# A change to a kernel

A Trainium2 kernel in Tile. Each change is traced through the code before it is run; then its result is given, and at the end why.

## The reference

~~~python
import numpy as np
def setup_inputs():
    batch, m, k, n = 16, 512, 512, 512
    return {
        "a": np.random.randn(batch, k, m).astype(np.float32),
        "b": np.random.randn(batch, n, k).astype(np.float32),
    }
def reference(a: np.ndarray, b: np.ndarray) -> np.ndarray:
    return np.matmul(a.transpose(0, 2, 1), b.transpose(0, 2, 1)).astype(np.float32)
import numpy as _np_drawn
_drawn = setup_inputs
def setup_inputs():
    _np_drawn.random.seed(27415084)
    return _drawn()
~~~

## The kernel

This version passes the check below.

~~~python
from contextlib import ExitStack
import concourse.bass as bass
import concourse.tile as tile
from concourse import bass_utils, mybir
from concourse.masks import make_identity
from concourse._compat import with_exitstack
@with_exitstack
def kernel_body(
    ctx: ExitStack,
    tc: tile.TileContext,
    a: bass.AP,
    b: bass.AP,
    out: bass.AP,
):
    nc = tc.nc
    P = 128
    B, K, M = a.shape
    _, N, _ = b.shape
    KO = K // P
    KJ = KO // 2
    MO = M // P
    NO = N // P
    assert B % 2 == 0 and B > 8
    f32 = mybir.dt.float32
    cdt = mybir.dt.bfloat16
    a_v = a.rearrange("b (ki ko) m -> b ki ko m", ko=KO)
    b_v = b.rearrange("b (ni no) k -> b ni no k", no=NO)
    out_v = out.rearrange("b (mi mo) n -> b mi mo n", mo=MO)
    LOADS = 4
    OUTS = 5
    LAG = 3
    TAIL = 3
    H = B // 2
    STORED = H - (H - OUTS) + 1
    stored = tc.alloc_semaphore("stored")
    all_stored = nc.sync.alloc_register("all_stored")
    with tc.tile_critical():
        sb = lambda name, shape, dt: ctx.enter_context(nc.sbuf_tensor(name, shape, dt))
        ps = lambda name, shape, dt: ctx.enter_context(nc.psum_tensor(name, shape, dt))
        sem = tc.alloc_semaphore
        a_sb = [sb(f"a_sb{s}", [P, KO, M], f32) for s in range(LOADS)]
        b_sb = [sb(f"b_sb{s}", [P, NO, K], f32) for s in range(LOADS)]
        o_sb = [sb(f"o_sb{s}", [P, 2, MO, N], f32) for s in range(OUTS)]
        a_bf = [sb(f"a_bf{s}", [P, KO, M], cdt) for s in range(2)]
        b_bf = [sb(f"b_bf{s}", [P, NO, K], cdt) for s in range(2)]
        bt_sb = [sb(f"bt_sb{s}", [P, KJ, N], f32) for s in range(2)]
        identity = sb("identity", [P, P], f32)
        bt_ps = [ps(f"bt_ps{s}", [P, KJ, NO, P], f32) for s in range(2)]
        o_ps = [ps(f"o_ps{s}", [P, MO // 2, N], f32) for s in range(2)]
        a_in = [sem(f"a_in{s}") for s in range(LOADS)]
        b_in = [sem(f"b_in{s}") for s in range(LOADS)]
        o_out = [sem(f"o_out{s}") for s in range(OUTS)]
        turned = sem("turned")
        summed = sem("summed")
        last_go = sem("last_go")
        id_go = sem("id_go")
        bc_go = sem("bc_go")
        bt_go = sem("bt_go")
        ac_go = sem("ac_go")
        od_go = sem("od_go")
        oa_go = sem("oa_go")
        def store(eng, j, part=slice(0, 2)):
            eng.dma_start(
                out_v[2 * j + part.start:2 * j + part.stop].rearrange("b p mo n -> p b mo n"),
                o_sb[j % OUTS][:, part],
            ).then_inc(o_out[j % OUTS] if j + OUTS < H else stored, 16)
        def run_sp(sp):
            for i in range(B):
                s, use = i % LOADS, i // LOADS
                if use:
                    sp.wait_ge(turned, i - LOADS + 1)
                sp.dma_start(b_sb[s][:], b_v[i]).then_inc(b_in[s], 16)
                if use:
                    sp.wait_ge(summed, MO * (i - LOADS) + 1)
                if i % 2 == 0 and i // 2 >= OUTS:
                    sp.wait_ge(o_out[i // 2 % OUTS], 16 * (i // 2 // OUTS))
                sp.dma_start(a_sb[s][:], a_v[i]).then_inc(a_in[s], 16)
            for j in range(H - TAIL, H - 1):
                sp.wait_ge(summed, MO * (2 * j + 2) + 3)
                store(sp, j)
            sp.wait_ge(summed, MO * (B - 1) + 3)
            store(sp, H - 1, slice(0, 1))
            sp.wait_ge(last_go, 3)
            store(sp, H - 1, slice(1, 2))
            sp.reg_mov(all_stored, 16 * STORED)
        def run_pool(pool):
            pool.sem_inc(od_go, 1)
            pool.sem_inc(oa_go, 1)
            pool.memset(identity[:], 0.0).then_inc(id_go, 1)
            pool.wait_ge(id_go, 1)
            pool.affine_select(
                out=identity[:],
                in_=identity[:],
                compare_op=mybir.AluOpType.not_equal,
                fill=1.0,
                base=0,
                pattern=[[-1, P]],
                channel_multiplier=1,
            ).then_inc(id_go, 1)
        def cast_a(eng, i, part, n):
            s = i % LOADS
            eng.wait_ge(a_in[s], 16 * (i // LOADS + 1))
            copy = eng.copy if eng is nc.scalar else eng.tensor_copy
            copy(a_bf[i % 2][:, part, :], a_sb[s][:, part, :]).then_inc(ac_go, n)
        def copy_out(eng, i, rm, go):
            q = rm if isinstance(rm, int) else rm.stop - 1
            eng.wait_ge(summed, MO * i + q + 1)
            copy = eng.copy if eng is nc.scalar else eng.tensor_copy
            h = q // 2
            p = rm - 2 * h if isinstance(rm, int) else slice(None)
            copy(o_sb[i // 2 % OUTS][:, i % 2, rm, :], o_ps[h][:, p, :]).then_inc(go, 1)
        def run_dve(dve):
            def cast_b(i, n=1):
                dve.wait_ge(b_in[i % LOADS], 16 * (i // LOADS + 1))
                dve.tensor_copy(b_bf[i % 2][:], b_sb[i % LOADS][:]).then_inc(bc_go, n)
            def turn(i):
                dve.wait_ge(turned, i + 1)
                dve.tensor_copy(
                    bt_sb[i % 2][:].rearrange("p j (ni no) -> p j ni no", no=NO),
                    bt_ps[i % 2][:].rearrange("p j no ni -> p j ni no"),
                ).then_inc(bt_go, 1)
            cast_b(0)
            cast_b(1)
            turn(0)
            for i in range(B - 1):
                copy_out(dve, i, slice(0, 2), od_go)
                turn(i + 1)
                if i + 2 < B:
                    cast_b(i + 2, n=1 if i + 3 < B else 2)
            cast_a(dve, B - 1, slice(KO // 2, KO), 1)
            copy_out(dve, B - 1, slice(0, 2), last_go)
        def run_act(act):
            cast_a(act, 0, slice(None), 2)
            for i in range(B - 2):
                cast_a(act, i + 1, slice(None), 2)
                copy_out(act, i, slice(2, 4), oa_go)
                j, odd = divmod(i - LAG, 2)
                if odd and 0 <= j < H - TAIL:
                    store(act, j)
            cast_a(act, B - 1, slice(0, KO // 2), 1)
            copy_out(act, B - 2, slice(2, 4), oa_go)
            copy_out(act, B - 1, 2, last_go)
            copy_out(act, B - 1, 3, last_go)
        def run_pe(pe):
            def take(s, n=1):
                pe.wait_ge(s, n).then_inc(s, -n)
            def turn(x):
                take(bc_go)
                w = b_bf[x][:].bitcast(f32).rearrange("p no (pk j) -> p no j pk", j=KJ)
                for j in range(KJ):
                    for no in range(NO):
                        last = pe.transpose(bt_ps[x][:, j, no, :], w[:, no, j, :], identity[:])
                last.then_inc(turned, 1)
            def half(x, h):
                a_r = a_bf[x][:].rearrange("p rk (pm rm) -> p rk rm pm", rm=MO)
                bt_h = bt_sb[x][:].bitcast(cdt).rearrange("p j (n h) -> p j h n", h=2)
                if h == 0:
                    take(bt_go)
                    take(ac_go, 2)
                take((od_go, oa_go)[h])
                for q in range(2):
                    for rk in range(KO):
                        last = pe.matmul(
                            o_ps[h][:, q, :],
                            a_r[:, rk, 2 * h + q, :],
                            bt_h[:, rk // 2, rk % 2, :],
                            start=(rk == 0),
                            stop=(rk == KO - 1),
                        )
                    last.then_inc(summed, 1)
            pe.wait_ge(id_go, 2)
            turn(0)
            with pe.Fori(0, B // 2) as _i:
                half(0, 0)
                turn(1)
                half(0, 1)
                half(1, 0)
                half(1, 1)
                turn(0)
        run_sp(nc.sync)
        run_pool(nc.gpsimd)
        run_dve(nc.vector)
        run_act(nc.scalar)
        run_pe(nc.tensor)
    nc.sync.wait_ge(stored, nc.sync.snap(all_stored))
_INS = ['a', 'b']
_OUTS = [((16, 512, 512), 'float32')]
def kernel(**inputs):
    import numpy as _np
    import concourse.bacc as _bacc
    import concourse.tile as _tile
    from concourse import mybir as _mybir
    from concourse.bass_utils import run_bass_kernel_spmd as _run
    nc = _bacc.Bacc("TRN2", target_bir_lowering=False, num_devices=1)
    arrays, args = {}, []
    for name in _INS:
        a = _np.ascontiguousarray(inputs[name])
        if a.dtype.kind in "iu":
            a = a.astype(_np.int64)
        arrays[f"in_{name}_dram"] = a
        args.append(nc.dram_tensor(f"in_{name}_dram", a.shape, _mybir.dt.from_np(a.dtype), kind="ExternalInput").ap())
    for i, (shape, dtype) in enumerate(_OUTS):
        dt = _mybir.dt.from_np(_np.dtype(dtype))
        args.append(nc.dram_tensor(f"out_{i}_dram", shape, dt, kind="ExternalOutput").ap())
    with _tile.TileContext(nc) as tc:
        kernel_body(tc, *args)
    r = _run(nc, [arrays], core_ids=[0])
    got = tuple(r.results[0][f"out_{i}_dram"] for i in range(len(_OUTS)))
    return got[0]
~~~

## The check

Each version is built for the chip and then run in the instruction-level simulator with its race detector on. The run must end, and the outputs must be finite and agree with the reference within bounds. A version can fail by a data race, a semaphore race, a deadlock, NaN or inf, wrong values, a read of memory that it has not written, or a refusal by the build. The simulator fills memory that was never written with NaN and refuses most reads of bytes that still belong to an earlier tile. Tile gives a tile its slot at its first write; tiles of one tag take their slots in the order in which the code first writes them, while other ready work may be reordered; a deadlock over slots is found when the kernel is built.

## Change 1, to the kernel above

~~~diff
--- before.py
+++ after.py
@@ -19,14 +19,15 @@
     KO = K // P
     KJ = KO // 2
     MO = M // P
-    NO = N // P
+    NR = 2 * N // P
     assert B % 2 == 0 and B > 8
     f32 = mybir.dt.float32
     cdt = mybir.dt.bfloat16
     a_v = a.rearrange("b (ki ko) m -> b ki ko m", ko=KO)
-    b_v = b.rearrange("b (ni no) k -> b ni no k", no=NO)
+    b_v = b.rearrange("(p g) (ni r) k -> p (g ni) r k", g=2, r=NR)
     out_v = out.rearrange("b (mi mo) n -> b mi mo n", mo=MO)
     LOADS = 4
+    PAIRS = 3
     OUTS = 5
     LAG = 3
     TAIL = 3
@@ -39,16 +40,16 @@
         ps = lambda name, shape, dt: ctx.enter_context(nc.psum_tensor(name, shape, dt))
         sem = tc.alloc_semaphore
         a_sb = [sb(f"a_sb{s}", [P, KO, M], f32) for s in range(LOADS)]
-        b_sb = [sb(f"b_sb{s}", [P, NO, K], f32) for s in range(LOADS)]
+        b_sb = [sb(f"b_sb{s}", [P, NR, K], f32) for s in range(PAIRS)]
         o_sb = [sb(f"o_sb{s}", [P, 2, MO, N], f32) for s in range(OUTS)]
         a_bf = [sb(f"a_bf{s}", [P, KO, M], cdt) for s in range(2)]
-        b_bf = [sb(f"b_bf{s}", [P, NO, K], cdt) for s in range(2)]
+        b_bf = sb("b_bf", [P, NR, K], cdt)
         bt_sb = [sb(f"bt_sb{s}", [P, KJ, N], f32) for s in range(2)]
         identity = sb("identity", [P, P], f32)
-        bt_ps = [ps(f"bt_ps{s}", [P, KJ, NO, P], f32) for s in range(2)]
+        bt_ps = ps("bt_ps", [P, KJ, NR, P], f32)
         o_ps = [ps(f"o_ps{s}", [P, MO // 2, N], f32) for s in range(2)]
         a_in = [sem(f"a_in{s}") for s in range(LOADS)]
-        b_in = [sem(f"b_in{s}") for s in range(LOADS)]
+        b_in = [sem(f"b_in{s}") for s in range(PAIRS)]
         o_out = [sem(f"o_out{s}") for s in range(OUTS)]
         turned = sem("turned")
         summed = sem("summed")
@@ -66,10 +67,11 @@
             ).then_inc(o_out[j % OUTS] if j + OUTS < H else stored, 16)
         def run_sp(sp):
             for i in range(B):
+                for p in ([0] if i == 0 else [(i + 1) // 2] if i % 2 and i + 1 < B else []):
+                    if p >= PAIRS:
+                        sp.wait_ge(turned, p - PAIRS + 1)
+                    sp.dma_start(b_sb[p % PAIRS][:], b_v[p]).then_inc(b_in[p % PAIRS], 16)
                 s, use = i % LOADS, i // LOADS
-                if use:
-                    sp.wait_ge(turned, i - LOADS + 1)
-                sp.dma_start(b_sb[s][:], b_v[i]).then_inc(b_in[s], 16)
                 if use:
                     sp.wait_ge(summed, MO * (i - LOADS) + 1)
                 if i % 2 == 0 and i // 2 >= OUTS:
@@ -110,23 +112,31 @@
             p = rm - 2 * h if isinstance(rm, int) else slice(None)
             copy(o_sb[i // 2 % OUTS][:, i % 2, rm, :], o_ps[h][:, p, :]).then_inc(go, 1)
         def run_dve(dve):
-            def cast_b(i, n=1):
-                dve.wait_ge(b_in[i % LOADS], 16 * (i // LOADS + 1))
-                dve.tensor_copy(b_bf[i % 2][:], b_sb[i % LOADS][:]).then_inc(bc_go, n)
-            def turn(i):
-                dve.wait_ge(turned, i + 1)
+            def cast_b(p, h):
+                n = 3 if h and p + 1 == H else 1
+                r = slice(h * NR // 2, (h + 1) * NR // 2)
+                dve.wait_ge(b_in[p % PAIRS], 16 * (p // PAIRS + 1))
+                dve.tensor_copy(b_bf[:, r, :], b_sb[p % PAIRS][:, r, :]).then_inc(bc_go, n)
+            def turn(p, g):
+                dve.wait_ge(turned, p + 1)
                 dve.tensor_copy(
-                    bt_sb[i % 2][:].rearrange("p j (ni no) -> p j ni no", no=NO),
-                    bt_ps[i % 2][:].rearrange("p j no ni -> p j ni no"),
+                    bt_sb[g][:].rearrange("p j (ni r) -> p j ni r", r=NR),
+                    bt_ps[:].rearrange("p j r (g ni) -> p g j ni r", g=2)[:, g],
                 ).then_inc(bt_go, 1)
-            cast_b(0)
-            cast_b(1)
-            turn(0)
-            for i in range(B - 1):
-                copy_out(dve, i, slice(0, 2), od_go)
-                turn(i + 1)
-                if i + 2 < B:
-                    cast_b(i + 2, n=1 if i + 3 < B else 2)
+            cast_b(0, 0)
+            cast_b(0, 1)
+            turn(0, 0)
+            for p in range(H):
+                if p:
+                    dve.wait_ge(summed, MO * 2 * p)
+                turn(p, 1)
+                if p + 1 < H:
+                    cast_b(p + 1, 0)
+                copy_out(dve, 2 * p, slice(0, 2), od_go)
+                if p + 1 < H:
+                    cast_b(p + 1, 1)
+                    copy_out(dve, 2 * p + 1, slice(0, 2), od_go)
+                    turn(p + 1, 0)
             cast_a(dve, B - 1, slice(KO // 2, KO), 1)
             copy_out(dve, B - 1, slice(0, 2), last_go)
         def run_act(act):
@@ -144,18 +154,20 @@
         def run_pe(pe):
             def take(s, n=1):
                 pe.wait_ge(s, n).then_inc(s, -n)
-            def turn(x):
+            def turn(h):
                 take(bc_go)
-                w = b_bf[x][:].bitcast(f32).rearrange("p no (pk j) -> p no j pk", j=KJ)
+                w = b_bf[:].bitcast(f32).rearrange("p r (pk j) -> p r j pk", j=KJ)
                 for j in range(KJ):
-                    for no in range(NO):
-                        last = pe.transpose(bt_ps[x][:, j, no, :], w[:, no, j, :], identity[:])
-                last.then_inc(turned, 1)
+                    for r in range(h * NR // 2, (h + 1) * NR // 2):
+                        last = pe.transpose(bt_ps[:, j, r, :], w[:, r, j, :], identity[:])
+                if h:
+                    last.then_inc(turned, 1)
             def half(x, h):
                 a_r = a_bf[x][:].rearrange("p rk (pm rm) -> p rk rm pm", rm=MO)
                 bt_h = bt_sb[x][:].bitcast(cdt).rearrange("p j (n h) -> p j h n", h=2)
                 if h == 0:
-                    take(bt_go)
+                    if x == 0:
+                        take(bt_go)
                     take(ac_go, 2)
                 take((od_go, oa_go)[h])
                 for q in range(2):
@@ -170,13 +182,15 @@
                     last.then_inc(summed, 1)
             pe.wait_ge(id_go, 2)
             turn(0)
-            with pe.Fori(0, B // 2) as _i:
+            turn(1)
+            with pe.Fori(0, H) as _i:
                 half(0, 0)
+                half(0, 1)
+                take(bt_go)
+                turn(0)
+                half(1, 0)
                 turn(1)
-                half(0, 1)
-                half(1, 0)
                 half(1, 1)
-                turn(0)
         run_sp(nc.sync)
         run_pool(nc.gpsimd)
         run_dve(nc.vector)
~~~

### Trace

1. Hunks in order.
- `NO` becomes `NR = 2 * N // P` = 8. `b_v` becomes 8 pairs of [128, 8, 512]. `PAIRS = 3`.
- `b_sb` is three 16 KiB slots, `b_bf` one 8 KiB buffer, `bt_ps` one [128, 2, 8, 128] tensor, and `b_in` three semaphores.
- `run_sp` loads B by pair, guarded by `turned`.
- `run_dve` has `cast_b(p, h)`, `turn(p, g)`, a new `summed` wait and a new order.
- PE `turn(h)` does half the rows and increments `turned` only when h=1. `take(bt_go)` moves, and the loop order changes.

2. Space. SBUF per partition: a_sb 32, b_sb 48, o_sb 80, a_bf 8, b_bf 8, bt_sb 8, identity 0.5, so 184.5 KiB against about 208 usable. PSUM: bt_ps 2·8·128·4 = 8 KiB (4 banks) plus o_ps 8 KiB, exactly 16 KiB as before. One transpose output is 512 bytes. Rows 0..3 lie in banks 0 (j=0) and 2 (j=1), rows 4..7 in banks 1 and 3. No output crosses a bank.

3. Do the indices still spell the product? In `"(p g) (ni r) k -> p (g ni) r k"`, g steps 262144 elements and ni steps 8·512 = 4096 with count 64. 64·4096 = 262144, so (g ni) is one uniform partition step. Partition g·64+ni holds rows n = 8ni+r of batch 2p+g. The transpose gives `bt_ps[pk, j, r, g*64+ni]`. The DVE copy picks g and writes `bt_sb[g]` at (ni r), which is n. The f32 word is 2pk+j, so bf16 k = 4pk+2j+h. A has k = 4ki+rk, and `rk // 2, rk % 2` selects j and h. Both copy operands are [128, 2, 64, 8], with fp32 PSUM in and SBUF out. The values agree.

4. Is each B pair loaded once and its slot free? i=0 loads p=0, i=1 p=1, i=3 p=2, i=5 p=3 after `turned`≥1, i=7 p=4 after 2, and i=13 p=7 after 5. i=15 is excluded by `i + 1 < B`. Slot 0 at p=3 was read by `cast_b(0, 0)` and `cast_b(0, 1)`. PE took both bc_go counts before the transposes that raise `turned` to 1. In general pair p-3 raises it to p-2, the awaited value. `b_in` counts 16, 32, 48 per slot, with one load in flight per slot.

5. Does bc_go balance? Each `turn` takes one: 2 initially plus 16 in eight trips = 18. DVE gives 2 for each of pairs 0..6 = 14, then 1 and 3 for pair 7 (`p + 1 == H` with h=1), total 18. Trip 7 repeats pair 7's transposes from the unchanged `b_bf`. Within a pair the increments come from one in-order engine, so half 0's count is met first.

6. Can `cast_b(p+1, 0)` overwrite `b_bf` rows still being transposed? DVE has passed `dve.wait_ge(turned, p + 1)` in `turn`. That increment sits on the last transpose of `turn(1)`, and the skill's PSUM page states that MATMULs complete in program order, so rows of both halves have been read.

7. Can PE `turn(0)` overwrite `bt_ps` while DVE still reads it? Each DVE turn reads parts of all four banks. Per trip PE takes bt_go twice: in `half(0, 0)` for `turn(p, 0)`, and just before `turn(0)` for `turn(p, 1)`. At p=0 DVE may raise bt_go to 2 before PE takes any; the order on DVE still makes count one the g=0 copy, and the second take needs both. Both readers have therefore finished before banks 0 and 2 are written, and banks 1 and 3 follow later. The next DVE read waits `turned`≥p+2, raised after both halves. Total bt_go: 16 given, 16 taken. The bank-collision rule of the Trainium skill's PSUM page is met by these waits.

8. `bt_sb` reuse. `turn(p+1, 0)` writes `bt_sb[0]`, last read by `half(0, 1)`, which ends at `summed` 8p+4; the preceding `copy_out(2p+1)` waited for 8p+6. `turn(p, 1)` writes `bt_sb[1]`, last read by `half(1, 1)` of trip p-1, ending at 8p; the new `dve.wait_ge(summed, MO * 2 * p)` is exactly 8p. First reads: `half(0, 0)` follows take one and `half(1, 0)` follows take two. An off-by-one would show here, and none does.

9. Deadlock, first trip. DVE does casts 0/0 and 0/1; PE does turn(0), turn(1); DVE turn(0,0), turn(0,1), cast(1,0). PE half(0,0) sets `summed` 2, half(0,1) 4, and turn(0) has bc_go. DVE copy_out(0) gives od_go and cast(1,1). PE half(1,0) reaches 6, turn(1) gives `turned` 2, half(1,1) reaches 8. DVE copy_out(1) passes at 6, turn(1,0) passes at `turned` 2, and the wait for 8 passes. No PE step needs a DVE step behind a wait on that PE step.

10. SP against this. At i=9, p=5 waits `turned`≥3 (trip 1), and the A load waits `summed`≥21, batch 5 in trip 2, which needs the half cast of pair 3, loaded at i=5. For odd i the needed pair is (i-3)/2, loaded at i-4. At i=10 `o_out[0]` needs ACT's store 0 after `summed`≥20, whose inputs are loaded. No circle.

11. Last trip. p=7: wait 56, turn(7,1), no cast, copy_out(14) after 58 gives od_go. DVE then casts half of a[15] into `a_bf[1]`, last read by batch 13 (56), passed. ac_go gets 1 from ACT and 1 from DVE; batch 14's 2 were taken before `summed` 58. od_go: 1 + 15 copies = 16 takes. copy_out(15) waits 62 and feeds last_go; 3 arrive in all.

12. Output path. Slots of `o_sb`, the stores and their `summed` thresholds are unchanged. The threshold 63 for store 7's first part follows half(1,1)'s take of oa_go, so copies of batch 14 by both engines are done. No `NO` survives in the file.

13. Weighing. The riskiest new access is PE `turn(0)` writing the single `bt_ps` while both group copies read it; the `take(bt_go)` placed before it closes that. The `summed` wait closes `bt_sb[1]`. Nothing fails on the printed lines; the forecast is a pass, with a small remainder for a build rule.

Verdict before the run: it passes the check (chance of passing: 90 in 100).

### Result

The version passed the check.

## Why change 1 passed

A near version failed with a data race:

~~~text
RaceCondition: Single-core race (core 0)
READ(b_bf) without proper synchronization with prior op WRITE(b_bf) which is DVE instruction #43, but this READ is only synchronized with DVE instructions through #42.
Prior Instruction I-208 : DVE TensorCopy out=[dt.bfloat16@b_bf_set+2048:[[4096, 128], [1, 2048]]] in=[dt.float32@b_sb1_set+2048:[[4096, 128], [1, 2048]]]  update:S[bc_go]+=2
Current Instruction I-358 :  PE Matmult out=[dt.float32@bt_ps_set+512:[[2048, 128], [1, 128]]] in=[dt.float32@identity_set:[[128, 128], [1, 128]], dt.float32@b_bf_set+1024:[[2048, 128], [2, 128]]] start_tensor_calc=True stop_tensor_calc=True is_transpose=True tile_size=(128, 128) tile_position=(0, 0) 
~~~

From that version to this one:

~~~diff
--- before.py
+++ after.py
@@ -114,5 +114,5 @@
         def run_dve(dve):
             def cast_b(p, h):
-                n = 1 if p + 1 < H else 2
+                n = 3 if h and p + 1 == H else 1
                 r = slice(h * NR // 2, (h + 1) * NR // 2)
                 dve.wait_ge(b_in[p % PAIRS], 16 * (p // PAIRS + 1))
~~~

The fragile place is the hand-off of `b_bf`, now one buffer filled by two casts per pair. `turn(1)` on PE has only `take(bc_go)` between it and rows 4..7, so the k-th unit on `bc_go` must mean that the k-th half is written.

PE takes 2 + 8·2 = 18 units. The pairs need 16, and the last trip repeats pair 7's transposes, so 2 more must come from somewhere. `n = 3 if h and p + 1 == H else 1` puts both extras on the very last cast: 1 after half 0, then 3 after half 1.

The near version also gave 18, but with `n = 1 if p + 1 < H else 2` both casts of pair 7 gave 2. After half 0 alone, PE could pass `turn(0)` and `turn(1)`. The message names that pair: I-208, the cast of the second half (`b_bf_set+2048`, `update:S[bc_go]+=2`), is DVE #43. PE's I-358 reads `b_bf_set+1024` as float32, the same byte offset, synchronized only through #42.

The deciding rule, from the code and the message, is that a count orders a read only if it cannot be reached without the write.

On a chip. No chip run of this version is shown, and a pass in the simulator leaves that open.

The trace in hindsight. The forecast was right. Step 5 decided it: it counted 18 takes against 14 + 1 + 3 and placed the extra units after half 1 of pair 7, which is where the near version broke. Steps 6 to 8 close the other new reuse, of `b_bf`, `bt_ps` and `bt_sb`. No step that the verdict rests on proved false; step 4's `b_in` count of 48 is reached only by slots 0 and 1, since slot 2 carries only pairs 2 and 5 and ends at 32. The pass settles the small doubt in step 13 about a build rule; no step rested on left-out lines.

To carry over. When a counting semaphore's surplus for a repeated last trip is moved onto a buffer filled in parts, check the count after each part as well as the total: extra units belong on the increment of the last write.
